# A change to a kernel

A Trainium2 kernel in raw Bass for eight cores. Each change is traced through the code before it is run; then its result is given, and at the end why.

## The inputs

From the reference program:

~~~python
D_MODEL = 1024
BATCH = 1
SEQ = 128
DEPTH = 1
DEC_BATCH = 1
DEC_SEQ = 2048
PAST_LEN = 256
GRID_W = 64
CHUNK = 128
D_A = 1024
H_A = 4
DH_A = D_A // H_A
D_B = 1024
G_B = 4
DG_B = D_B // G_B
N_IF = 2 * 2 * H_A
N_IN = 5 * D_A + N_IF + 3 * D_B + 2 * D_MODEL
EPS = 1e-6
kernel_name = "hybrid_mlstm_gmlp_diffusion_step"
_drawn_inputs = setup_inputs
def setup_inputs(seed: int = 0) -> dict:
    key = jax.random.key(seed)
    ks = jax.random.split(key, 20)
    nrm = lambda k, shape, s: jax.random.normal(k, shape, jnp.float32) * s
    f_bias = jnp.linspace(3.0, 6.0, H_A, dtype=jnp.float32)
    b_if = jnp.stack([nrm(ks[9], (DEPTH, 2, H_A), 0.1),
                      f_bias + nrm(ks[10], (DEPTH, 2, H_A), 0.1)], axis=2)
    return {
        "x_prompt": nrm(ks[0], (BATCH, SEQ, D_MODEL), 1.0),
        "x_sample": nrm(ks[1], (DEC_BATCH, DEC_SEQ, D_MODEL), 1.0),
        "c": nrm(ks[2], (DEC_BATCH, D_MODEL), 1.0),
        "state_C": nrm(ks[3], (DEC_BATCH, DEPTH, 2, H_A, DH_A, DH_A), 0.5),
        "state_n": nrm(ks[4], (DEC_BATCH, DEPTH, 2, H_A, DH_A), 0.5),
        "state_m": nrm(ks[5], (DEC_BATCH, DEPTH, 2, H_A), 1.0),
        "c_ctx": nrm(ks[6], (D_MODEL,), 1.0),
        "norm_g": 1.0 + nrm(ks[7], (DEPTH, D_MODEL), 0.02),
        "w_ada": nrm(ks[8], (DEPTH, D_MODEL, 3 * D_MODEL), 0.5 * D_MODEL ** -0.5),
        "b_ada": nrm(ks[11], (DEPTH, 3 * D_MODEL), 0.02),
        "w_in": nrm(ks[12], (DEPTH, D_MODEL, N_IN), D_MODEL ** -0.5),
        "b_if": b_if,
        "g_sgu": 1.0 + nrm(ks[13], (DEPTH, D_B), 0.02),
        "w_s": nrm(ks[14], (DEPTH, G_B, CHUNK, CHUNK), CHUNK ** -0.5),
        "b_s": 1.0 + nrm(ks[15], (DEPTH, G_B, CHUNK), 0.1),
        "w_proj_a": nrm(ks[16], (DEPTH, D_A, D_MODEL), D_A ** -0.5),
        "w_proj_b": nrm(ks[17], (DEPTH, D_B, D_MODEL), D_B ** -0.5),
        "w_out": nrm(ks[18], (DEPTH, D_MODEL, D_MODEL), D_MODEL ** -0.5),
        "norm_f": 1.0 + nrm(ks[19], (D_MODEL,), 0.02),
    }
def setup_inputs(seed=0):
    import zlib
    import numpy as np
    out = dict(_drawn_inputs(seed))
    spreads = {}
    factors = {'state_C': 8.0,
     'state_n': 4.378,
     'state_m': 6.591,
     'g_sgu': 8.0,
     'b_s': 4.942,
     'norm_f': 2.84}
    for name, (base, spread) in spreads.items():
        noise = np.random.default_rng([zlib.crc32(name.encode()), seed]).standard_normal(out[name].shape)
        drawn = base * np.exp(spread * noise) if base else spread * noise
        out[name] = __import__('jax').numpy.asarray(drawn.astype(out[name].dtype))
    for name, factor in factors.items():
        out[name] = (out[name] * factor).astype(out[name].dtype)
    return out
~~~

## The kernel

This version passes the check below. Parts that the changes do not touch are left out, as marked.

~~~python
from contextlib import ExitStack
import numpy as np
import concourse.bass as bass
from concourse import mybir
F32 = mybir.dt.float32
F32R = mybir.dt.float32r
ALU = mybir.AluOpType
ACT = mybir.ActivationFunctionType
AX = mybir.AxisListType
CORES = 8
P = 128
D = 1024
KT = D // P
H = 4
DH = D // H
# ... lines 16 to 18 left out
N_IF = 4 * H
LAT = 16
OWNC = LAT // CORES
OWN = OWNC * P
CTXO = P // CORES
TOK = CTXO + OWN
REM = LAT - OWNC
NCH = 1 + OWNC + REM
HO = TOK + P
NU = 2 + REM // 2
PAIRS = KT // 2
PER_PAIR = 4
MOD_UNITS = PAIRS * PER_PAIR
EPS = 1e-6
# ... lines 33 to 41 left out
PASSES = ((1, 0), (0, 1), (0, 0))
class Step:
    def __init__(self, kind, j, g, units, i):
        self.kind, self.j, self.g, self.units, self.i, self.p = kind, j, g, units, i, i % 2
def make_steps():
# ... lines 47 to 53 left out
    for kind, j in order:
        n = 4 if kind == "kv" else 2
        units = list(range(unit, unit + n))
# ... lines 57 to 60 left out
STEPS, UNITS = make_steps()
# ... lines 62 to 73 left out
FIRST_PART = [s for s in STEPS if FIRST["q"] <= s.i < FIRST["kv"]]
SPILL = {n: (OUT_TO[s.kind], (n - (s.kind in ("z", "zb"))) % 3) for n, s in enumerate(FIRST_PART) if s.kind in OUT_TO}
BY_ACT = ("q", "o", "u", "ga", "gb")
def spills_before(slot, n):
    return sum(m < n and at == slot for m, (_, at) in SPILL.items())
def staged_before(n, by_act):
    return sum((s.kind in BY_ACT) == by_act for s in FIRST_PART[:n])
HOOKS = {i: [] for i in range(len(STEPS) + 1)}
MID = {LATE + 5: [("mix", k) for k in range(4)]}
for _at, _name, _arg in [
        (5, "mix", 4), (5, "mix", 5), (5, "mix", 6), (5, "mix", 7), (6, "scores", 0), (7, "heads", 0), (8, "turn", 0), (8, "scores", 1), (9, "heads", 1),
        (10, "turn", 1), (10, "scores", 2), (10, "cscores", 0), (11, "heads", 2), (12, "turn", 2), (12, "scores", 3), (12, "cden", 0),
        (13, "heads", 3), (14, "turn", 3), (14, "cheads", 0), (15, "ckeys", 0), (16, "cstate", 0)]:
    HOOKS[LATE + _at].append((_name, _arg))
# ... lines 88 to 95 stand in the diff
_at = 0
for _name, _n in (("ident", P), ("ones", P), ("sum_parts", 2), ("b_ada", 3 * KT), ("norm_g", KT), ("upto", 2 * P), ("role", 2 * REM * H),
                  ("rolemask", 2 * REM * H), ("cmask", 2 * CTXO), ("cupto", 2 * CTXO), ("pair_if", N_IF), ("b_if", N_IF), ("m0", 2 * H),
                  ("g_sgu", KT), ("norm_f", KT)):
    CONST[_name] = (_at, _at + _n)
    _at += _n
N_CONST = _at
N_FIRST = CONST["norm_g"][1]
def build(nc):
# ... lines 105 to 129 left out
    def sem(name):
        return top.enter_context(nc.semaphore(name))
    def sb(stack, name, shape, dt=F32):
        return stack.enter_context(nc.sbuf_tensor(name, shape, dt))
    with top:
# ... lines 135 to 152 left out
        modT = sb(top, "modT", [P, 3 * KT, 2])
        modA = sb(top, "modA", [P, KT, 2])
        rcol = sb(top, "rcol", [P, 4 + 3])
        neghalf = sb(top, "neghalf", [P, 1])
# ... lines 157 to 171 left out
        ident, ones, pair_if, sum_parts = (const(n) for n in ("ident", "ones", "pair_if", "sum_parts"))
# ... lines 173 to 176 left out
        b_ada, norm_g, g_sgu, norm_f = (const(n) for n in ("b_ada", "norm_g", "g_sgu", "norm_f"))
# ... lines 178 to 219 left out
        yT, uz, yblo = same_place(late, ("yT", [P, KT, TOK], F32), ("uz", [P, KT, TOK], F32), ("yblo", [P, KT, TOK], F32R))
        mg_sum, mglo = raw_and_part(late, "mglo", [P, KT, TOK])
        ga_ring = [sb(late, f"ga_ring{s}", [P, 2, TOK]) for s in range(2)]
        haT, yalo = raw_and_part(late, "yalo", [P, KT, TOK])
        ybhi, mghi, vb = same_place(late, ("ybhi", [P, KT, TOK], F32R), ("mghi", [P, KT, TOK], F32R), ("vb", [P, OWNC + 1, D], F32))
# ... lines 225 to 236 left out
        zs = [sb(late, f"zs{s}", [P, 2, TOK]) for s in range(2)]
        vss = sb(late, "vss", [P, 2, OWNC + 1])
# ... lines 239 to 250 left out
        yacc = sb(late, "yacc", [P, 2, TOK])
# ... lines 252 to 254 left out
        xown = qT
        late.close()
        blk = [top.enter_context(nc.psum_tensor(f"blk{p}", [P, 2, 512], F32)) for p in range(2)]
        side01 = top.enter_context(nc.psum_tensor("side01", [P, 2, 512], F32))
        side2 = top.enter_context(nc.psum_tensor("side2", [P, 512], F32))
        side3 = top.enter_context(nc.psum_tensor("side3", [P, 512], F32))
        side = [side01[:, 0, :], side01[:, 1, :], side2[:, :], side3[:, :]]
# ... lines 262 to 264 left out
        w_hi, w_split, w_used = sem("w_hi"), sem("w_split"), sem("w_used")
# ... lines 266 to 284 left out
        late_loaded = {n: sem(f"late_{n}") for n in ("small", "q", "o", "u", "gb", "xown")}
# ... lines 286 to 298 left out
        y_made, ysq_made, y_step, ysum, ycol, yms, ypow, ydiag, ybcast, y_scaled, y_stored = (
            sem(n) for n in ("y_made", "ysq_made", "y_step", "ysum", "ycol", "yms", "ypow", "ydiag", "ybcast", "y_scaled", "y_stored"))
        y_half, y_weighted = sem("y_half"), sem("y_weighted")
        def w_raw(n):
            return wraw_end[:, :] if SLOT[n] == RING - 1 else wraw[:, SLOT[n], :]
        def w_part(r, n):
            if SLOT[n] == RING - 1:
                return (whi_end, wlo_end)[r][:, :]
            return (whi, wlo)[r][:, SLOT[n], :]
# ... lines 308 to 323 left out
        def roots(u):
            at = 2 * (u % 2) if u else 4
# ... lines 326 to 331 left out
        STEP_OF = [0, 1] + [3 + (u - 2) * 9 // 4 for u in range(2, NU)]
# ... lines 333 to 339 left out
        for n, (first, last) in enumerate(MODULATED):
            at = STEP_OF[last] + 3
# ... lines 342 to 350 left out
        GROUPED = [(0, 3, 1)] + [(3 + at, min(4, REM - at), 1 + min(at + 4, REM)) for at in range(0, REM, 4)]
# ... lines 352 to 367 left out
        def block_done(eng, s):
            if s.kind == "kv" and s.g < GROUPS - 1:
                eng.wait_ge(kv_done, s.j * (GROUPS - 1) + s.g + 1)
            else:
                eng.wait_ge(w_used, s.units[-1] + 1)
# ... lines 373 to 381 left out
        with nc.Block() as block:
            @block.sync
            def _(sp):
# ... lines 385 to 433 left out
                for f in range(0, KT, 2):
                    sp.wait_ge(y_scaled, f // 2 + 1)
                    sp.dma_start(y_out[:, f:f + 2, :], yT[:, f:f + 2, :]).then_inc(y_stored, 16)
                sp.wait_ge(y_stored, 16 * KT // 2)
            @block.gpsimd
            def _(pool):
                nc.gpsimd.memset(neghalf[:, :], -0.5).then_inc(half_made, 1)
# ... lines 441 to 443 left out
                def tree(u):
                    nonlocal steps_of_tree
                    pool.wait_ge(sq_done, u)
                    if u == 1:
                        sq = h_raw(0, 1)
                        part = [sq[:, 0:n, :] for n in (4, 2, 1)], [sq[:, n:2 * n, :] for n in (4, 2, 1)]
                    else:
                        sq = h_raw(0, u).rearrange("p c k t -> p c (k t)")
                        part = [sq[:, :, 0:n * P] for n in (4, 2, 1)], [sq[:, :, n * P:2 * n * P] for n in (4, 2, 1)]
# ... lines 453 to 460 left out
                def power(u):
                    pool.wait_ge(ms_done, u + 1)
                    if u:
                        nc.gpsimd.tensor_tensor(roots(u), roots(u), neghalf[:, 0:1].broadcast_to([P, len(token_tiles(u))]), ALU.pow).then_inc(pow_done, 1)
# ... lines 465 to 488 left out
                pool.wait_ge(w_used, STEPS[LAST_KV].units[-1] + 1)
# ... lines 490 to 494 left out
                def after(step):
                    pool.wait_ge(w_used, STEPS[LATE + step].units[-1] + 1)
# ... lines 497 to 509 left out
                nc.gpsimd.tensor_tensor(vss[:, 1, :], vss[:, 1, :], neghalf[:, 0:1].broadcast_to([P, OWNC + 1]),
                                        ALU.pow).then_inc(vpow_done, 1)
# ... lines 512 to 524 left out
                pool.dma_start(xown[:, :, :], x_own).then_inc(late_loaded["xown"], 16)
                y_steps = 0
                def sum_squares(j):
                    nonlocal y_steps
                    pool.wait_ge(ysq_made, j + 1)
                    op = nc.gpsimd.tensor_tensor(yacc[:, min(j, 1), :], zs[j % 2][:, 0, :], zs[j % 2][:, 1, :], ALU.add)
                    if j:
# ... lines 532 to 534 left out
                        op = nc.gpsimd.tensor_tensor(yacc[:, 0, :], yacc[:, 0, :], yacc[:, 1, :], ALU.add)
                    op.then_inc(ysum, 1)
                    pool.wait_ge(ysum, j + 1)
                for h in range(H):
                    if h < 2:
                        pool.wait_ge(mg32, h + 1)
                        pool.dma_start(ga_ring[h][:, :, :], own_d[3][:, 2 * h + 4:2 * h + 6, :]).then_inc(ga_loaded[h], 16)
                    if h == 3:
                        sum_squares(0)
                        sum_squares(1)
                    if h == 0:
# ... lines 546 to 554 stand in the diff
                def split(n):
                    act.wait_ge(w_loaded[SLOT[n]], 16 * SLOT[:n + 1].count(SLOT[n]))
                    nc.scalar.activation(w_part(0, n), w_raw(n), ACT.Copy).then_inc(w_hi, 1)
                def square(u):
                    act.wait_ge(x_loaded[u if u < 2 else 2 + u % 2], 16 if u < 2 else 32 * (u // 2))
                    nc.scalar.activation(h_raw(0, u), raw_x(u), ACT.Square).then_inc(sq_done if u else first_sq, 1)
                def modulate(n, half):
# ... lines 562 to 566 left out
                    for k in HALVES[half]:
                        h32 = hrem_raw[1][:, 2 * (first - 2):2 * (last - 1), k, :] if n else hown_raw[1][:, k, TOK:HO]
                        done = nc.scalar.activation(h32, h32, ACT.Identity, bias=modT[:, shift_of(k), r:r + 1], scale=modA[:, k, r:r + 1])
                    done.then_inc(h32_done, 1)
                def high(n, c):
                    act.wait_ge(h32_done, 2 * (n + 1))
                    nc.scalar.activation(chunk_part(0, c), chunk_raw(1, c), ACT.Copy).then_inc(hhi_done, 1)
                def high_pair(j):
                    act.wait_ge(pair32, j + 1)
                    two = slice(2 * j, 2 * j + 2)
                    nc.scalar.activation(hown[0][:, two, 0:TOK], hown_raw[1][:, two, 0:TOK], ACT.Copy).then_inc(pair_hi, 1)
                def evacuate(s):
                    b = blk[s.p]
                    n = s.i - FIRST["q"]
                    if s.kind in BY_ACT + ("z", "zb"):
                        block_done(act, s)
                        if spills_before(n % 3, n):
                            act.wait_ge(spilled[n % 3], 16 * spills_before(n % 3, n))
                        if s.kind in ("q", "u"):
                            nc.scalar.activation(stage[n % 3], b[:, :, 0:TOK], ACT.Copy,
                                                 scale=DH ** -0.5 if s.kind == "q" else 1.0).then_inc(stage_act, 1)
                        else:
                            nc.scalar.activation(stage[n % 3], b[:, :, 0:TOK], ACT.Sigmoid).then_inc(stage_act if s.kind in BY_ACT else z_sig, 1)
                    elif s.kind == "kv":
                        block_done(act, s)
                        for c in range(2):
                            m = chunk_number(s, c)
                            if m == 0:
                                act.wait_ge(chain, 22)
                            if m >= SLOTS:
                                act.wait_ge(own_done, (m - SLOTS) // 2 + 1)
                            nc.scalar.activation(kslot[m % SLOTS][0], b[:, c, 0:DH], ACT.Copy,
                                                 scale=ew[:, 2 * s.g + c, s.j:s.j + 1])
                            nc.scalar.activation(vslot[m % SLOTS][0][:, 0:DH], b[:, c, DH:2 * DH], ACT.Copy).then_inc(kv_hi, 1)
                    elif s.kind == "kT":
                        block_done(act, s)
                        nc.scalar.activation(kT[:, 2 * s.j:2 * s.j + 2, :], b[:, :, 0:NK], ACT.Copy).then_inc(kT_made, 1)
                    elif s.kind == "vb":
                        block_done(act, s)
                        cols = slice(s.j * DH, (s.j + 1) * DH)
                        nc.scalar.activation(vb[:, 0:2, cols], b[:, 0, :].rearrange("p (c n) -> p c n", c=2), ACT.Copy)
                        nc.scalar.activation(vb[:, 2, cols], b[:, 1, 0:DH], ACT.Copy).then_inc(vb_made, 1)
                    elif s.kind == "pa":
                        act.wait_ge(mg32, s.j + 1)
                        nc.scalar.activation(mghi[:, 2 * s.j:2 * s.j + 2, :], mg_sum[:, 2 * s.j:2 * s.j + 2, :], ACT.Copy).then_inc(mg_hi, 1)
                    elif s.kind == "out":
                        if s.j >= 2:
                            act.wait_ge(ysum, s.j - 1)
                        if s.j < 3:
# ... lines 616 to 624 stand in the diff
                        for d in range(2):
                            act.wait_ge(g_made, 2 * h + d + 1)
                            nc.scalar.activation(sc[:, d, :], Gb[:, d, :], ACT.Exp, bias=MS[:, d * H + h:d * H + h + 1],
                                                 scale=-1.0).then_inc(sc_made, 1)
                        for d in range(2):
                            act.wait_ge(arg_made, 2 * h + d + 1)
                            cut = P if d else 2 * P
                            for c, (lo, hi) in enumerate(((0, cut), (cut, 3 * P))):
                                last = nc.scalar.activation(pr[:, d, lo:hi], pr[:, d, lo:hi], ACT.Exp, bias=X[:, d, 1 + c, h:h + 1])
# ... lines 634 to 637 left out
                    elif name == "mix" and arg == KT - 1:
                        act.wait_ge(yb32, KT)
                        nc.scalar.activation(ybhi[:, :, :], uz[:, :, :], ACT.Copy).then_inc(yb_hi, 1)
                def high_ya(n):
                    lo, hi = YA_TILES[n]
                    act.wait_ge(ya32, n + 1)
                    nc.scalar.activation(yahi[:, lo:hi, :], haT[:, lo:hi, :], ACT.Copy).then_inc(ya_hi, 1)
# ... lines 645 to 655 left out
                nc.scalar.activation(few_if[0], wif, ACT.Copy).then_inc(wif_hi, 1)
# ... lines 657 to 663 left out
                for s in STEPS:
# ... lines 665 to 667 left out
                    if i == CH:
                        act.wait_ge(chain, 2)
                        nc.scalar.activation(AB, AB, ACT.Exp, scale=-1.0).then_inc(chain, 1)
# ... lines 671 to 676 left out
                    for at, n in enumerate(ahead(s)):
                        split(n)
                        if at == 0:
                            for u in SQUARED_AT[i]:
                                square(u)
                            for part in MODULATED_AT[i]:
                                modulate(*part)
                    for part in HIGH_AT[i]:
                        high(*part)
                    if i == LATE + 3:
                        act.wait_ge(em_arg, 1)
                        nc.scalar.activation(em[:, :, :, :], em[:, :, :, :], ACT.Exp, scale=-1.0).then_inc(em_made, 1)
                    if i == LATE + 4:
                        act.wait_ge(cem_arg, 1)
                        nc.scalar.activation(cem[:, :, :], cem[:, :, :], ACT.Exp, scale=-1.0).then_inc(cem_made, 1)
                    if i == FIRST["kT"]:
                        act.wait_ge(vb_made, 4)
                        for c in range(OWNC + 1):
                            if c:
                                act.wait_ge(vss_done, c)
# ... lines 697 to 707 stand in the diff
                def take(b):
                    if uses[b]:
                        pe.wait_ge(side_read[b], uses[b])
                    elif b < 2:
                        pe.wait_ge(s_made, H * GROUPS)
# ... lines 713 to 717 left out
                    return side[b]
                def full(inst, b):
                    inst.then_inc(side_full[b], 1)
                def mod_products(m):
                    j, uu = m // PER_PAIR, m % PER_PAIR
                    pe.wait_ge(m_loaded[m], 16)
                    if uu == 0 and j >= 2:
                        pe.wait_ge(rows_taken, j - 1)
                    half, cols = uu % 2, slice((uu // 2) * DH, (uu // 2 + 1) * DH)
                    for k in range(4):
                        q = 32 * k
                        last = nc.tensor.matmul(blk[1][q:q + 32, j % 2, cols], csil[:, 4 * half + k, :], w_mod_at(m)[:, k * DH:(k + 1) * DH],
                                                start=(half == 0), stop=(half == 1), tile_position=(0, q))
                    last.then_inc(m_used, 1)
                def first_products(s, K):
                    uu, k = K // 4, K % 4
                    n = s.units[uu]
                    for f in range(2):
                        for q, (l, r) in enumerate(PASSES):
# ... lines 737 to 752 stand in the diff
                        pe.wait_ge(*block_read(STEPS[s.i - 2]))
                    if s.kind == "kv":
                        if s.j == 0:
                            pe.wait_ge(h_ready, 1 + 2 * s.g + 2)
                        for uu, n in enumerate(s.units):
                            if s.g == 0:
                                pe.wait_ge(w_split, n + 1)
                            for c in range(2):
                                for k in range(2):
                                    K = 2 * uu + k
                                    for q, (l, r) in enumerate(PASSES):
                                        last = nc.tensor.matmul(b[:, c, :], hrem[l][:, 2 * s.g + c, K, :],
                                                                w_part(r, n)[:, k * 512:(k + 1) * 512],
                                                                start=(K == 0 and q == 0), stop=(K == KT - 1 and q == 2))
                            if s.g == GROUPS - 1 and uu < 3:
                                last.then_inc(w_used, 1)
                        last.then_inc(w_used if s.g == GROUPS - 1 else kv_done, 1)
                    elif s.kind in ("v", "vb"):
                        for c in range(OWNC + 1):
                            lo = CTXO + c * P
                            out = b[:, c // 2, (c % 2) * DH:(c % 2 + 1) * DH]
                            for uu, n in enumerate(s.units):
                                pe.wait_ge(w_split, n + 1)
                                for k in range(4):
                                    K = 4 * uu + k
                                    for q, (l, r) in enumerate(PASSES):
                                        last = nc.tensor.matmul(out, hown[l][:, K, lo:lo + P], w_part(r, n)[:, k * DH:(k + 1) * DH],
                                                                start=(K == 0 and q == 0), stop=(K == KT - 1 and q == 2))
                                if c == OWNC:
                                    last.then_inc(w_used, 1)
                            if c == 0:
                                for name, arg in MID.get(s.i, []):
                                    hook(name, arg)
                    else:
                        src, lo, hi = {"kT": (hown, CTXO, HO), "pb": ((ybhi, yblo), 0, TOK), "pa": ((yahi, yalo), 0, TOK),
                                       "out": ((mghi, mglo), 0, TOK)}.get(s.kind, (hown, 0, TOK))
# ... lines 789 to 795 stand in the diff
                            if uu:
                                for u in between:
                                    spread(u)
                            for f in range(2):
                                for k in range(4):
                                    K = 4 * uu + k
                                    if s.kind == "pa" and s.j == 0 and f == 0 and K in [lo for lo, _ in YA_TILES]:
                                        pe.wait_ge(ya_made, [lo for lo, _ in YA_TILES].index(K) + 1)
                                    if s.kind == "out" and s.j == 0 and f == 0 and K % 2 == 0:
                                        pe.wait_ge(mg_made, K // 2 + 1)
                                    for q, (l, r) in enumerate(PASSES):
                                        last = nc.tensor.matmul(b[:, f, 0:hi - lo], w_part(l, n)[:, k * DH + f * P:k * DH + (f + 1) * P],
                                                                src[r][:, K, lo:hi], start=(K == 0 and q == 0), stop=(K == KT - 1 and q == 2))
# ... lines 809 to 815 left out
                def sum_squares(u):
# ... lines 817 to 822 left out
                    bank = norm_bank(u)
                    for t, (lo, hi) in enumerate(token_tiles(u)):
                        part = h_raw(0, u)[:, t, 0, :] if u >= 2 else h_raw(0, u)[:, 0, lo:hi]
                        last = nc.tensor.matmul(bank[0:hi - lo, t:t + 1], part, ones[:, 0:1], start=True, stop=True)
                    last.then_inc(ss_done, 1)
                def spread(u):
                    pe.wait_ge(diag_done, u + 1)
                    bank = norm_bank(u)
# ... lines 831 to 834 left out
                def gates(n):
                    first, chunks, units = GROUPED[n]
                    w = chunks * P
                    if n == 0:
                        pe.wait_ge(h_ready, units)
                        pe.wait_ge(wif_split, 1)
                        pe.wait_ge(mod_made, PAIRS)
                        for K in range(KT):
                            at = 2 * N_IF * K
# ... lines 844 to 855 left out
                def turn_gates(n):
                    first, chunks, _ = GROUPED[n]
# ... lines 858 to 999 left out
                pe.wait_ge(w_split, 1)
# ... lines 1001 to 1003 left out
                for K in range(1, KT):
                    if K % 2 == 0:
                        pe.wait_ge(pair_ready, K // 2 + 1)
                    if K == 4:
                        last.then_inc(w_used, 1)
                        pe.wait_ge(w_split, 2)
                    last = first_products(q0, K)
                last.then_inc(w_used, 1)
                for s in STEPS:
# ... lines 1013 to 1030 left out
                    if i == CH + 1:
                        pe.wait_ge(chain, 14)
                        nc.tensor.transpose(side[3][0:4 * H, 0:P], MX[:, :], ident).then_inc(chain, 1)
                    if i == CH + 2:
                        pe.wait_ge(chain, 17)
                        nc.tensor.matmul(side[3][:, P:P + 4 * H], ones[0:4 * H, :], mrow[:, 1:1 + 4 * H], start=True, stop=True).then_inc(chain, 1)
# ... lines 1037 to 1039 left out
                    if i == t0:
                        own_state(STEPS[i - 1])
                        out = take(3)
                        for d in range(2):
                            for c in range(OWNC):
                                last = nc.tensor.transpose(out[0:H, d * OWN + c * P:d * OWN + (c + 1) * P], X[:, d, 1 + c, :], ident)
                        full(last, 3)
                    if i == t0 + 2:
                        out = take(3)
                        pe.wait_ge(cm_made, 1)
                        for d in range(2):
                            for c in range(OWNC):
                                last = nc.tensor.transpose(out[:, (d * OWNC + c) * H:(d * OWNC + c + 1) * H], CM[:, d, c * P:(c + 1) * P], ident[0:H, 0:H])
                        full(last, 3)
                        out = take(2)
                        full(nc.tensor.transpose(out[:, 0:P], cA[:, :, :].rearrange("p d t -> p (d t)"), ident), 2)
                    if i == t0 + 3:
                        out = take(3)
                        pe.wait_ge(cg_made, 1)
                        nc.tensor.matmul(out[:, 0:P], ones, cdiag[:, :], start=True, stop=True)
# ... lines 1060 to 1077 stand in the diff
                chained = 0
                def then(inst):
                    nonlocal chained
                    chained += 1
                    inst.then_inc(dve_step, 1)
                    dve.wait_ge(dve_step, chained)
# ... lines 1084 to 1086 left out
                def filled(b):
                    uses[b] += 1
                    dve.wait_ge(side_full[b], uses[b])
                    return side[b]
                def split(n):
                    dve.wait_ge(w_hi, n + 1)
                    nc.vector.tensor_tensor(w_part(1, n), w_raw(n), w_part(0, n).bitcast(F32), ALU.subtract).then_inc(w_split, 1)
                def mean_square(u):
                    dve.wait_ge(ss_done, u + 1)
                    bank = norm_bank(u)
                    if u:
                        nc.vector.tensor_scalar(roots(u), bank[:, 0:len(token_tiles(u))], 1.0 / D, EPS, ALU.mult, ALU.add).then_inc(ms_done, 1)
# ... lines 1099 to 1111 left out
                def scale(u):
                    dve.wait_ge(bcast_done, u + 1)
                    bank = norm_bank(u)
# ... lines 1115 to 1119 left out
                def first_squares():
                    sq = h_raw(0, 0)
                    dve.wait_ge(first_sq, 1)
                    for n, half in enumerate((4, 2, 1)):
                        nc.vector.tensor_tensor(sq[:, 0:half, :], sq[:, 0:half, :], sq[:, half:2 * half, :], ALU.add).then_inc(first_tree, 1)
                        dve.wait_ge(first_tree, n + 1)
                def take_rows(j):
# ... lines 1127 to 1129 left out
                    nc.vector.tensor_copy(mod_rows[:, j % 2, :], blk[1][:, j % 2, :]).then_inc(rows_taken, 1)
                def make_mod(j):
                    four, two = slice(4 * j, 4 * j + 4), slice(2 * j, 2 * j + 2)
# ... lines 1133 to 1135 left out
                    nc.vector.scalar_tensor_tensor(out=modA[:, two, :], in0=modT[:, 4 * j + 2:4 * j + 4, :], scalar=1.0,
                                                   in1=norm_g[:, two].unsqueeze(2).broadcast_to([P, 2, 2]),
                                                   op0=ALU.add, op1=ALU.mult).then_inc(mod_made, 1)
# ... lines 1139 to 1148 left out
                def low_pair(j):
                    two = slice(2 * j, 2 * j + 2)
# ... lines 1151 to 1158 left out
                def evacuate(s):
                    b = blk[s.p]
                    two = slice(2 * s.j, 2 * s.j + 2)
                    if s.kind in ("z", "zb"):
                        n = s.i - FIRST["q"]
                        dve.wait_ge(z_sig, sum(t.kind in ("z", "zb") for t in FIRST_PART[:n + 1]))
                        dve.wait_ge(*block_read(STEPS[s.i - 1]))
                        then(nc.vector.tensor_tensor(stage[n % 3], stage[n % 3], b[:, :, 0:TOK], ALU.mult))
                        nc.vector.tensor_tensor(stage[(n - 1) % 3], stage[(n - 1) % 3], stage[n % 3], ALU.mult).then_inc(stage_dve, 1)
                    elif s.kind == "kv":
                        for c in range(2):
# ... lines 1170 to 1173 left out
                            nc.vector.tensor_tensor(vslot[m % SLOTS][1][:, 0:DH], b[:, c, DH:2 * DH],
                                                    vslot[m % SLOTS][0][:, 0:DH].bitcast(F32), ALU.subtract).then_inc(kv_lo, 1)
                    elif s.kind == "v":
                        block_done(dve, s)
                        nc.vector.tensor_copy(vN[:, 0:2, s.j, 0:DH], b[:, 0, :].rearrange("p (c n) -> p c n", c=2))
                        nc.vector.tensor_copy(vN[:, 2, s.j, 0:DH], b[:, 1, 0:DH]).then_inc(v_made, 1)
                    elif s.kind == "pb":
                        block_done(dve, s)
                        if s.j == 0:
                            dve.wait_ge(late_loaded["gb"], 16)
                        nc.vector.tensor_tensor(mg_sum[:, two, :], mg_sum[:, two, :], b[:, :, 0:TOK], ALU.mult).then_inc(pb_made, 1)
                    elif s.kind == "pa":
                        block_done(dve, s)
                        ga = ga_ring[s.j % 2][:, :, :]
                        dve.wait_ge(ga_loaded[s.j % 2], 16 * (s.j // 2 + 1))
                        then(nc.vector.tensor_tensor(ga, ga, b[:, :, 0:TOK], ALU.mult))
                        if s.j == 0:
# ... lines 1191 to 1212 stand in the diff
                    nc.vector.tensor_tensor(mglo[:, two, :], mg_sum[:, two, :], mghi[:, two, :].bitcast(F32), ALU.subtract).then_inc(mg_made, 1)
                def state_start(h):
                    dve.wait_ge(s_loaded[h % 2], 16 * (h // 2 + 1))
                    for d in range(2):
                        last = nc.vector.tensor_scalar(state[h % 2][:, d, :, :], state[h % 2][:, d, :, :],
                                                       EXs[:, d * H + h:d * H + h + 1], None, ALU.mult)
                    last.then_inc(s_init, 1)
                def state_add(s):
# ... lines 1221 to 1230 left out
                    nc.vector.scalar_tensor_tensor(out=st[:, 1, :, :], in0=side01[:, :, 0:DE], scalar=role[:, 1, 2 * s.g, 0:1],
                                                   in1=st[:, 1, :, :], op0=ALU.mult, op1=ALU.add).then_inc(s_made, 1)
# ... lines 1233 to 1274 left out
                def chain_maxima():
                    dve.wait_ge(chain, 15)
                    link(nc.vector.tensor_reduce(mrow[:, 0:1], side[3][0:4 * H, 0:P], AX.X, ALU.max), 16)
                    nc.vector.tensor_scalar(mrow[:, 1:1 + 4 * H], ident[0:4 * H, 0:4 * H], mrow[:, 0:1], None, ALU.mult).then_inc(chain, 1)
# ... lines 1279 to 1286 left out
                def chain_slots():
# ... lines 1288 to 1293 left out
                    nc.vector.tensor_tensor(ew[:, :, :], EXr[:, 0, :, :], EXr[:, 1, :, :], ALU.add).then_inc(chain, 1)
# ... lines 1295 to 1318 left out
                def own_stabilisers():
# ... lines 1320 to 1325 left out
                    nc.vector.tensor_tensor(em[:, :, :, :], em[:, :, :, :], BT[:, 0, :, 1:1 + OWNC, :], ALU.add).then_inc(em_arg, 1)
# ... lines 1327 to 1329 left out
                    nc.vector.tensor_scalar(cdiag[:, :], ident, cgm[:, 0:1], None, ALU.mult).then_inc(cg_made, 1)
                def context_stabilisers():
# ... lines 1332 to 1334 left out
                    nc.vector.tensor_tensor(flat, cG[:, :, :].rearrange("p d t -> p (d t)"), got[:, P:2 * P], ALU.add).then_inc(cem_arg, 1)
# ... lines 1336 to 1346 left out
                def hook(name, arg):
# ... lines 1348 to 1374 left out
                    elif name == "heads":
# ... lines 1376 to 1380 left out
                        for t in range(OWNC):
                            nc.vector.tensor_scalar(hn[:, t, :], nums[2 * t][:, 0:DH], den[:, 2 * t, 0:1], None, ALU.mult).then_inc(side_read[2 * t], 1)
                        for t in range(OWNC):
                            dve.wait_ge(side_read[2 * t], uses[2 * t])
                            nc.vector.scalar_tensor_tensor(out=hn[:, t, :], in0=nums[2 * t + 1][:, 0:DH], scalar=den[:, 2 * t + 1, 0:1],
                                                           in1=hn[:, t, :], op0=ALU.mult, op1=ALU.add).then_inc(side_read[2 * t + 1], 1)
# ... lines 1387 to 1396 left out
                    elif name == "mix":
# ... lines 1398 to 1403 left out
                        nc.vector.scalar_tensor_tensor(out=mixt, in0=got[:, 0:TOK], scalar=g_sgu[:, k:k + 1], in1=bsr[:, k // HT, :],
                                                       op0=ALU.mult, op1=ALU.add).then_inc(side_read[k % 4], 1)
# ... lines 1406 to 1422 left out
                    elif name == "cden":
# ... lines 1424 to 1432 left out
                        nc.vector.tensor_tensor(cps[:, :, :], cP[:, 0:H, :], cP[:, H:2 * H, :], ALU.add).then_inc(cps_made, 1)
                    elif name == "cheads":
                        nc.vector.tensor_tensor(haT[:, :, 0:CTXO], filled(3)[:, 0:KT * CTXO].rearrange("p (k t) -> p k t", k=KT),
                                                gateA[:, :, 0:CTXO], ALU.mult).then_inc(side_read[3], 1)
# ... lines 1437 to 1444 left out
                    elif name == "gate_turn":
                        parts = filled(2)[:, 0:2 * KT].rearrange("p (k j) -> p k j", j=2)
                        nc.vector.tensor_tensor(modT[:, 2 * KT:, :], parts, b_ada[:, 2 * KT:].unsqueeze(2).broadcast_to([P, KT, 2]),
                                                ALU.add).then_inc(side_read[2], 1)
# ... lines 1449 to 1462 left out
                def low_ya(n):
                    lo, hi = YA_TILES[n]
                    dve.sem_inc(ya32, 1)
                    dve.wait_ge(ya_hi, n + 1)
                    nc.vector.tensor_tensor(yalo[:, lo:hi, :], haT[:, lo:hi, :], yahi[:, lo:hi, :].bitcast(F32), ALU.subtract).then_inc(ya_made, 1)
# ... lines 1468 to 1500 left out
                for s in STEPS:
# ... lines 1502 to 1508 left out
                    for n in GATES_AT[i - 1] if i else []:
# ... lines 1510 to 1514 left out
                        nc.vector.tensor_copy(if_rows[0:parts, 0:w], side[1][0:parts, 0:w]).then_inc(rows_copied, 1)
# ... lines 1516 to 1545 left out
                    for k, n in enumerate(ahead(s)):
# ... lines 1547 to 1550 left out
                    for u in SCALED_AT[i]:
                        scale(u)
                    if i == FIRST["kv"]:
                        chain_slots()
                    for c in LOW_AT[i]:
                        low(c)
                    if i == LATE + 4:
                        dve.wait_ge(vss_done, OWNC + 1)
# ... lines 1559 to 1578 stand in the diff
def head_order(core):
    return [(core // 2 + h) % H for h in range(H)]
def by_head(w, lo, axis, order):
    at = lo + (np.array(order)[:, None] * DH + np.arange(DH)).ravel()
    return np.take(w, at, axis=axis)
def lay_units(w_in, w_pa, w_pb, w_out, order):
# ... lines 1585 to 1589 left out
    for s in STEPS:
        if s.g:
            continue
        if s.kind == "kv":
            t = np.concatenate([tiles(mine["kT"], s.j * DH, DH), tiles(mine["v"], s.j * DH, DH)], axis=2)
# ... lines 1595 to 1605 left out
        for uu in range(PER_PAIR):
# ... lines 1607 to 1621 left out
    before = np.arange(REM) < core * OWNC
# ... lines 1623 to 1628 left out
def kernel(x_prompt, x_sample, c, state_C, state_n, state_m, c_ctx, norm_g, w_ada, b_ada, w_in, b_if,
# ... lines 1630 to 1655 left out
    in_maps, units = [], {}
    for core in range(CORES):
        order = head_order(core)
        if core % 2 == 0:
            units = {"w_units": lay_units(f(w_in)[0], f(w_proj_a)[0], f(w_proj_b)[0], f(w_out)[0], order)}
# ... lines 1661 to 1688 left out
~~~

## The check

Each version is built for the chip and then run in the instruction-level simulator with its race detector on. The run must end, and the outputs must be finite and agree with the reference within bounds. A version can fail by a data race, a semaphore race, a deadlock, NaN or inf, wrong values, a read of memory that it has not written, or a refusal by the build. The simulator fills memory that was never written with NaN and refuses most reads of bytes that still belong to an earlier tile.

## Change 1, to the kernel above

~~~diff
--- before.py
+++ after.py
@@ -88,8 +88,9 @@
 HOOKS[LAST_KV - 2].append(("gate_half", 0))
 HOOKS[LAST_KV - 1].append(("gate_half", 1))
 HOOKS[LAST_KV].append(("gate_turn", 0))
-Y_TILES = ((0, P), (P, 2 * P), (2 * P, TOK))
+Y_TILES = ((0, CTXO), (CTXO, CTXO + P), (CTXO + P, TOK))
 Y_BANKS = (2, 0, 1)
+Y_PARTS = ((0, CTXO + P, (0, 1)), (CTXO + P, TOK, (2,)))
 YA_AFTER = (("cheads", 0),)
 YA_TILES = ((0, 8),)
 CONST = {}
@@ -546,9 +547,12 @@
                         pool.wait_ge(cst_copied, 1)
                         pool.dma_start(state_out, Sh[0][:, :, :, :]).then_inc(cst_stored, 16)
                 sum_squares(2)
-                pool.wait_ge(yms, 1)
-                nc.gpsimd.tensor_tensor(vss[:, 0, 0:2], vss[:, 0, 0:2], neghalf[:, 0:1].broadcast_to([P, 2]), ALU.pow)
-                nc.gpsimd.tensor_tensor(vss[0:CTXO, 0, 2:3], vss[0:CTXO, 0, 2:3], neghalf[0:CTXO, 0:1], ALU.pow).then_inc(ypow, 1)
+                for part, (_, _, at) in enumerate(Y_PARTS):
+                    pool.wait_ge(yms, part + 1)
+                    for t in at:
+                        w = Y_TILES[t][1] - Y_TILES[t][0]
+                        last = nc.gpsimd.tensor_tensor(vss[0:w, 0, t:t + 1], vss[0:w, 0, t:t + 1], neghalf[0:w, 0:1], ALU.pow)
+                    last.then_inc(ypow, 1)
                 pool.wait_ge(cst_stored, 16)
             @block.scalar
             def _(act):
@@ -616,9 +620,23 @@
                             act.wait_ge(y_made, s.j + 1)
                             nc.scalar.activation(zs[s.j % 2][:, :, :], yT[:, 2 * s.j:2 * s.j + 2, :], ACT.Square).then_inc(ysq_made, 1)
                         else:
-                            for f in range(2):
-                                act.wait_ge(y_made, s.j + f + 1)
-                                nc.scalar.activation(zs[1][:, f, :], yT[:, 2 * s.j + f, :], ACT.Square).then_inc(ysq_made, 1)
+                            n = 0
+                            for lo, hi, _ in Y_PARTS:
+                                for f in range(2):
+                                    act.wait_ge(y_made, s.j + n + 1)
+                                    nc.scalar.activation(zs[1][:, f, lo:hi], yT[:, 2 * s.j + f, lo:hi], ACT.Square).then_inc(ysq_made, 1)
+                                    for ft in ((0, 1), (2, 3, 4), (5,), ())[n]:
+                                        if ft == 0:
+                                            act.wait_ge(ysq_made, 3)
+                                        weighted(ft)
+                                    n += 1
+                            act.wait_ge(ysq_made, 7)
+                            weighted(6)
+                            weighted(7)
+                def weighted(ft):
+                    last = nc.scalar.activation(yT[:, ft, :], yT[:, ft, :], ACT.Copy, scale=norm_f[:, ft:ft + 1])
+                    if ft % 2:
+                        last.then_inc(y_weighted, 1)
                 def hook(name, arg):
                     if name == "scores":
                         h = arg
@@ -697,11 +715,6 @@
                             nc.scalar.activation(wss[:, :, :].rearrange("p g t -> p (g t)")[:, 0:D], vb[:, c, :], ACT.Square,
                                                  accum_out=vss[:, 0, c:c + 1]).then_inc(vss_done, 1)
                 evacuate(STEPS[-1])
-                act.wait_ge(ysq_made, 5)
-                for ft in range(KT):
-                    last = nc.scalar.activation(yT[:, ft, :], yT[:, ft, :], ACT.Copy, scale=norm_f[:, ft:ft + 1])
-                    if ft % 2:
-                        last.then_inc(y_weighted, 1)
             @block.tensor
             def _(pe):
                 uses = [0] * 4
@@ -737,16 +750,34 @@
                             last = nc.tensor.matmul(blk[s.p][:, f, 0:TOK], w_part(l, n)[:, k * DH + f * P:k * DH + (f + 1) * P],
                                                     hown[r][:, K, 0:TOK], start=(K == 0 and q == 0), stop=(K == KT - 1 and q == 2))
                     return last
-                def last_products(s):
-                    for f in range(2):
-                        for uu, n in enumerate(s.units):
-                            pe.wait_ge(w_split, n + 1)
-                            for k in range(4):
-                                K = 4 * uu + k
-                                for q, (l, r) in enumerate(PASSES):
-                                    last = nc.tensor.matmul(blk[s.p][:, f, 0:TOK], w_part(l, n)[:, k * DH + f * P:k * DH + (f + 1) * P],
-                                                            (mghi, mglo)[r][:, K, :], start=(K == 0 and q == 0), stop=(K == KT - 1 and q == 2))
-                        last.then_inc(y_half, 1)
+                def last_products(s, part, f):
+                    lo, hi, _ = Y_PARTS[part]
+                    if part:
+                        pe.wait_ge(y_made, 3)
+                    for uu, n in enumerate(s.units):
+                        pe.wait_ge(w_split, n + 1)
+                        for k in range(4):
+                            K = 4 * uu + k
+                            for q, (l, r) in enumerate(PASSES):
+                                last = nc.tensor.matmul(blk[(s.p, 1 - s.p)[part]][:, f, lo:hi], w_part(l, n)[:, k * DH + f * P:k * DH + (f + 1) * P],
+                                                        (mghi, mglo)[r][:, K, lo:hi], start=(K == 0 and q == 0), stop=(K == KT - 1 and q == 2))
+                    last.then_inc(y_half, 1)
+                def norm_sums(part):
+                    if part == 0:
+                        pe.wait_ge(ysum, 3)
+                    for n, squares in enumerate((yacc[:, 0, :], zs[1][:, 0, :], zs[1][:, 1, :])):
+                        if n:
+                            pe.wait_ge(ysq_made, 3 + 2 * part + n)
+                        for t in Y_PARTS[part][2]:
+                            lo, hi = Y_TILES[t]
+                            last = nc.tensor.matmul(sums[t][0:hi - lo, 0:1], squares[:, lo:hi], ones[:, 0:1], start=(n == 0), stop=(n == 2))
+                    last.then_inc(ycol, 1)
+                def norm_spread(part):
+                    pe.wait_ge(ydiag, part + 1)
+                    for t in Y_PARTS[part][2]:
+                        lo, hi = Y_TILES[t]
+                        last = nc.tensor.matmul(side[part][:, P + lo:P + hi], ones[0:hi - lo, :], yacc[0:hi - lo, 1, lo:hi], start=True, stop=True)
+                    last.then_inc(ybcast, 1)
                 def block_products(s, between):
                     b = blk[s.p]
                     if s.i >= 2:
@@ -789,7 +820,6 @@
                         if s.kind == "pb" and s.j == 0:
                             pe.wait_ge(yb_made, 1)
                         if s is STEPS[-1]:
-                            last_products(s)
                             return
                         for uu, n in enumerate(s.units):
                             pe.wait_ge(w_split, n + 1)
@@ -1060,18 +1090,16 @@
                         full(nc.tensor.matmul(out[:, P:2 * P], ones, cB[:, :, :].rearrange("p d t -> p (d t)"), start=True, stop=True), 3)
                     for name, arg in HOOKS[i]:
                         hook(name, arg)
+                end = STEPS[-1]
+                last_products(end, 0, 0)
+                last_products(end, 0, 1)
+                last_products(end, 1, 0)
                 sums = [take(b) for b in Y_BANKS]
-                pe.wait_ge(ysum, 3)
-                for n, part in enumerate((yacc[:, 0, :], zs[1][:, 0, :], zs[1][:, 1, :])):
-                    if n:
-                        pe.wait_ge(ysq_made, 3 + n)
-                    for t, (lo, hi) in enumerate(Y_TILES):
-                        last = nc.tensor.matmul(sums[t][0:hi - lo, 0:1], part[:, lo:hi], ones[:, 0:1], start=(n == 0), stop=(n == 2))
-                last.then_inc(ycol, 1)
-                pe.wait_ge(ydiag, 1)
-                for t, (lo, hi) in enumerate(Y_TILES):
-                    last = nc.tensor.matmul(sums[0][:, P + lo:P + hi], ones[0:hi - lo, :], yacc[0:hi - lo, 1, lo:hi], start=True, stop=True)
-                last.then_inc(ybcast, 1)
+                norm_sums(0)
+                last_products(end, 1, 1)
+                norm_sums(1)
+                norm_spread(0)
+                norm_spread(1)
             @block.vector
             def _(dve):
                 uses = [0] * 4
@@ -1191,22 +1219,44 @@
                             dve.wait_ge(pb_made, 4)
                         nc.vector.tensor_tensor(mg_sum[:, two, :], mg_sum[:, two, :], ga, ALU.add).then_inc(mg32, 1)
                     elif s.kind == "out":
-                        if s.j < 3:
-                            block_done(dve, s)
+                        block_done(dve, s)
                         if s.j == 0:
                             dve.wait_ge(late_loaded["xown"], 16)
                         for f in range(2):
-                            ft = 2 * s.j + f
-                            if s.j == 3:
-                                dve.wait_ge(y_half, f + 1)
-                            for lo, hi, j in ((0, CTXO, 0), (CTXO, TOK, 1)):
-                                last = nc.vector.scalar_tensor_tensor(out=yT[:, ft, lo:hi], in0=b[:, f, lo:hi],
-                                                                      scalar=modT[:, 2 * KT + ft, j:j + 1], in1=xown[:, ft, lo:hi],
-                                                                      op0=ALU.mult, op1=ALU.add)
-                            if s.j == 3:
-                                last.then_inc(y_made, 1)
-                        if s.j < 3:
-                            last.then_inc(y_made, 1)
+                            last = y_tile(s, f, 0, TOK, b)
+                        last.then_inc(y_made, 1)
+                def y_tile(s, f, start, end, bank):
+                    ft = 2 * s.j + f
+                    for lo, hi, j in ((0, CTXO, 0), (CTXO, TOK, 1)):
+                        lo, hi = max(lo, start), min(hi, end)
+                        if lo < hi:
+                            last = nc.vector.scalar_tensor_tensor(out=yT[:, ft, lo:hi], in0=bank[:, f, lo:hi],
+                                                                  scalar=modT[:, 2 * KT + ft, j:j + 1], in1=xown[:, ft, lo:hi],
+                                                                  op0=ALU.mult, op1=ALU.add)
+                    return last
+                def last_tile(part, f):
+                    dve.wait_ge(y_half, 2 * part + f + 1)
+                    y_tile(STEPS[-1], f, *Y_PARTS[part][:2], blk[(STEPS[-1].p, 1 - STEPS[-1].p)[part]]).then_inc(y_made, 1)
+                def norm_means(part):
+                    dve.wait_ge(ycol, part + 1)
+                    for t in Y_PARTS[part][2]:
+                        w = Y_TILES[t][1] - Y_TILES[t][0]
+                        last = nc.vector.tensor_scalar(vss[0:w, 0, t:t + 1], side[Y_BANKS[t]][0:w, 0:1], 1.0 / D, EPS, ALU.mult, ALU.add)
+                    last.then_inc(yms, 1)
+                def norm_diagonal(part):
+                    dve.wait_ge(ypow, part + 1)
+                    for t in Y_PARTS[part][2]:
+                        lo, hi = Y_TILES[t]
+                        last = nc.vector.tensor_scalar(yacc[0:hi - lo, 1, lo:hi], ident[0:hi - lo, 0:hi - lo], vss[0:hi - lo, 0, t:t + 1], None, ALU.mult)
+                    last.then_inc(ydiag, 1)
+                def norm_scale(part, n):
+                    lo, hi, _ = Y_PARTS[part]
+                    two = yT[:, 2 * n:2 * n + 2, lo:hi]
+                    dve.wait_ge(ybcast, part + 1)
+                    dve.wait_ge(y_weighted, n + 1)
+                    op = nc.vector.tensor_tensor(two, two, side[part][:, P + lo:P + hi].unsqueeze(1).broadcast_to([P, 2, hi - lo]), ALU.mult)
+                    if part:
+                        op.then_inc(y_scaled, 1)
                 def merged_low(s):
                     two = slice(2 * s.j, 2 * s.j + 2)
                     dve.wait_ge(mg_hi, s.j + 1)
@@ -1559,20 +1609,20 @@
                         nc.vector.tensor_scalar(vss[:, 1, :], vss[:, 0, :], 1.0 / D, EPS, ALU.mult, ALU.add).then_inc(vms_done, 1)
                     for name, arg in MID.get(i, []):
                         hook(name, arg)
-                evacuate(STEPS[-1])
-                dve.wait_ge(ycol, 1)
-                for t, (lo, hi) in enumerate(Y_TILES):
-                    last = nc.vector.tensor_scalar(vss[0:hi - lo, 0, t:t + 1], side[Y_BANKS[t]][0:hi - lo, 0:1], 1.0 / D, EPS, ALU.mult, ALU.add)
-                last.then_inc(yms, 1)
-                dve.wait_ge(ypow, 1)
-                for t, (lo, hi) in enumerate(Y_TILES):
-                    last = nc.vector.tensor_scalar(yacc[0:hi - lo, 1, lo:hi], ident[0:hi - lo, 0:hi - lo], vss[0:hi - lo, 0, t:t + 1], None, ALU.mult)
-                last.then_inc(ydiag, 1)
-                dve.wait_ge(ybcast, 1)
+                last_tile(0, 0)
+                last_tile(0, 1)
+                last_tile(1, 0)
+                norm_means(0)
+                last_tile(1, 1)
+                norm_diagonal(0)
+                norm_means(1)
+                norm_scale(0, 0)
+                norm_scale(0, 1)
+                norm_diagonal(1)
+                norm_scale(0, 2)
+                norm_scale(0, 3)
                 for n in range(KT // 2):
-                    two = yT[:, 2 * n:2 * n + 2, :]
-                    dve.wait_ge(y_weighted, n + 1)
-                    nc.vector.tensor_tensor(two, two, side[Y_BANKS[0]][:, P:P + TOK].unsqueeze(1).broadcast_to([P, 2, TOK]), ALU.mult).then_inc(y_scaled, 1)
+                    norm_scale(1, n)
         return nc
 def tiles(w, lo, n):
     return w[:, lo:lo + n].reshape(KT, P, n).transpose(1, 0, 2)
~~~

### Trace

1. Hunks in order.
- Constants: `Y_TILES` becomes (0,16), (16,144), (144,272), since CTXO=16, P=128 and TOK=272. `Y_PARTS` is new: part 0 is columns 0:144 with tiles 0 and 1, part 1 is 144:272 with tile 2.
- Pool: the pow on `vss` runs per part, with waits `yms` 1, 2 and incs `ypow` 1, 2.
- Scalar: the j=3 squares go into `zs[1]` in four pieces, with `weighted(ft)` on `yT` interleaved. The old tail loop is removed, with its wait `ysq_made` 5.
- Tensor: `last_products` takes a part and f, and part 1 goes to `blk[1 - s.p]`. `norm_sums` and `norm_spread` run per part. The call moves out of `block_products` to after the step loop.
- Vector: `y_tile`, `last_tile`, `norm_means`, `norm_diagonal` and `norm_scale` are new, and the tail is reordered.

2. Tiles against tensors. The tile widths are 16, 128 and 128, all at most 128 partitions for `sums[t][0:hi - lo, 0:1]`. `vss` is [P,2,3], so t=2 fits. `yacc[0:w,1,lo:hi]` reaches column 272 of TOK. `side[1][:, P+144:P+272]` is 272:400, inside the 512 fp32 of a bank.

3. Does the PE overwrite `blk` while it is still read? `block_products(STEPS[-1])` still runs `pe.wait_ge(*block_read(STEPS[s.i - 2]))` before it returns, so `blk[s.p]` is guarded for part 0. `blk[1 - s.p]` last held out j=2, whose only printed reader is the DVE; that evacuation ends with `last.then_inc(y_made, 1)`, the third. `if part: pe.wait_ge(y_made, 3)` closes it.

4. Bank conflicts in the last block. f selects a whole 2 KiB bank.
- While the DVE reads `blk[p][:,0]`, the PE writes `blk[p][:,1]`.
- While the DVE reads `blk[p][:,1]`, the PE writes `blk[1-p][:,0]`.
- While the DVE reads `blk[1-p][:,0]`, the PE writes side banks or `blk[1-p][:,1]`.
Each read waits on its own `y_half`: 1, 2, 3, 4 from `2 * part + f + 1`, and the PE increments them in the order (0,0), (0,1), (1,0), (1,1). MATMULs complete in program order by the Trainium skill's TensorE page, so these counts are sound.

5. Do the accumulation flags survive the split? Each group has start at K=0,q=0 and stop at K=7,q=2, and owns its bank. The PSUM page of the Trainium skill says a first matmul clears the bits of the whole bank. Parts 0 and 1 are in different tensors, so neither clears the other. The interleaved `norm_sums(0)` writes `side2` and `side0` only.

6. Operands of the moved products. `mghi`/`mglo` were waited for through `mg_made` for K 0,2,4,6 in out j=0. Each call waits `w_split` for both units. No printed engine stages newer units over the last slots. `last_products` incremented no `w_used` before, so no such increment is lost. HOOKS and loop work at the last index now precede the products. The printed hook at the highest LATE offset is LATE+16, while cheads at LATE+14 precedes four pa and four out steps, so no printed hook needs the old order.

7. DVE tiles. `y_tile(..., 0, 144)`: first trip (0,16) with modulation j=0, second (16,144) with j=1. For (144,272): the first trip gives lo=144, hi=16 and is skipped, the second gives (144,272) with j=1. `last` is set in both cases. For j<3 both ranges run whole. `y_made` goes 1,2,3, then 4,5,6,7.

8. Scalar squares. At j=3 `act.wait_ge(ysum, 2)` covers the Pool's read of `zs[1]` for j=1.
- n=0: wait `y_made` 4, square [f=0, 0:144], `ysq_made` 4, then weighted 0 and 1.
- n=1: wait 5, square f=1, `ysq_made` 5, then weighted 2, 3, 4.
- n=2: wait 6, square f=0 144:272, `ysq_made` 6, then weighted 5.
- n=3: wait 7, `ysq_made` 7, no weighting.
- After `act.wait_ge(ysq_made, 7)`: weighted 6 and 7.
The tuple has four entries, so index 3 is legal. The assignment n=0 replaces a value no longer needed in this branch.

9. Could `weighted` overwrite a `yT` tile before its square has read it? Tiles 0 to 5 were squared in j=0..2; the wait `ysq_made` 3 comes before ft 0. Tiles 6 and 7 wait for 7. The DVE writes of tiles 6 and 7 are covered by `y_made` 7. Odd ft give `y_weighted` 1,2,3,4. The replaced wait of 5 is covered by 3 and 7.

10. `norm_sums(0)`: `ysum` 3, then `ysq_made` 4 and 5. It reads `zs[1]` 0:144, while ACT may be writing 144:272; these are disjoint. `norm_sums(1)`: 3+2+1=6 and 7, exactly the later pieces. `yacc[:,0,:]` stays unwritten after `ysum` 3.

11. Can the tail deadlock? `ysum` 3 needs only `ysq_made` 3. The DVE issues tiles (0,0), (0,1), (1,0) before waiting `ycol` 1; the PE needs `ysq_made` 5, hence `y_made` 5, already given. The PE then makes `y_half` 4, the DVE `y_made` 7, and ACT `ysq_made` 7. `norm_sums(1)` gives `ycol` 2. The PE reaches `norm_spread(0)`, whose `ydiag` 1 needs `ypow` 1, needing `yms` 1: all issued earlier. `norm_scale(0,0)` and `(0,1)` need `ybcast` 1 and `y_weighted` 2. `norm_diagonal(1)` needs `ypow` 2 from `yms` 2, which `norm_means(1)` issued before. No cycle exists.

12. Side banks. `take` is called for 2, 0, 1 and keeps its `side_read` waits. `sums` is assigned before the closure runs. `norm_means(0)` reads side2 and side0 while the PE works in side1 or `blk`. `norm_spread(0)` rewrites side0 only after `ydiag` 1, which follows the means through `yms` and `ypow`. `norm_scale(0,*)` reads side0 while `norm_spread(1)` writes side1, a different bank; `ydiag` 2 follows the read of side1 by `norm_means(1)`.

13. Small operands. Pool pow on `vss[0:w,0,t:t+1]` and `neghalf[0:w,0:1]` is all SBUF. For t=0 only partitions 0:16 are computed, and `norm_diagonal` reads only those. The Pool works on column 0 or 1 while the DVE writes column 2. The diagonal blocks for tiles 0 and 1 are separate regions of `yacc[:,1,:]`; its older Pool contents were consumed by `ysum` 3. Each spread reads exactly the block written. `norm_scale` takes one PSUM tensor input.

14. Does the store see part 0? `y_scaled` is incremented only by `norm_scale(1, n)`, n=0..3, giving 4. All `norm_scale(0, *)` precede these on the strict-FIFO Vector queue. The DVE page says the next op starts only after the pipe empties, though that is not a read fence for a same-engine successor; here the successor touches disjoint columns, and the DMA waits on the later op's completion. Every column of each pair is scaled once. The store of pair f waits f//2+1.

15. The arithmetic is unchanged: the same sums of squares, the same mean and pow, with weighting before scaling. The riskiest new access is part 1 writing `blk[1 - s.p]`, closed by `pe.wait_ge(y_made, 3)`; next is the unsignalled part-0 scaling, closed by the later `y_scaled` increment. No fault remains from the printed lines, so a pass is the forecast.

Verdict before the run: it passes the check (chance of passing: 88 in 100).

### Result

The version passed the check. It also gave the right result on a Trainium2 chip.

## Why change 1 passed

A near version failed with a data race:

~~~text
PsumBankConflict: PSUM bank conflict (core 0): PE WRITE(blk1) and the earlier DVE READ(blk1) both use PSUM bank 2, partitions 0-31, and nothing orders them: the earlier instruction is DVE instruction #665 and engine PE is only synchronized with DVE instructions through #659.
[cut]
~~~

From that version to this one (the hunks that bear on the fault; one other is left out):

~~~diff
--- before.py
+++ after.py
@@ -751,5 +751,8 @@
                                                     hown[r][:, K, 0:TOK], start=(K == 0 and q == 0), stop=(K == KT - 1 and q == 2))
                     return last
-                def last_products(s, lo, hi, f):
+                def last_products(s, part, f):
+                    lo, hi, _ = Y_PARTS[part]
+                    if part:
+                        pe.wait_ge(y_made, 3)
                     for uu, n in enumerate(s.units):
                         pe.wait_ge(w_split, n + 1)
@@ -757,5 +760,5 @@
                             K = 4 * uu + k
                             for q, (l, r) in enumerate(PASSES):
-                                last = nc.tensor.matmul(blk[s.p][:, f, lo:hi], w_part(l, n)[:, k * DH + f * P:k * DH + (f + 1) * P],
+                                last = nc.tensor.matmul(blk[(s.p, 1 - s.p)[part]][:, f, lo:hi], w_part(l, n)[:, k * DH + f * P:k * DH + (f + 1) * P],
                                                         (mghi, mglo)[r][:, K, lo:hi], start=(K == 0 and q == 0), stop=(K == KT - 1 and q == 2))
                     last.then_inc(y_half, 1)
@@ -1222,12 +1224,12 @@
                             dve.wait_ge(late_loaded["xown"], 16)
                         for f in range(2):
-                            last = y_tile(s, f, 0, TOK)
+                            last = y_tile(s, f, 0, TOK, b)
                         last.then_inc(y_made, 1)
-                def y_tile(s, f, start, end):
+                def y_tile(s, f, start, end, bank):
                     ft = 2 * s.j + f
                     for lo, hi, j in ((0, CTXO, 0), (CTXO, TOK, 1)):
                         lo, hi = max(lo, start), min(hi, end)
                         if lo < hi:
-                            last = nc.vector.scalar_tensor_tensor(out=yT[:, ft, lo:hi], in0=blk[s.p][:, f, lo:hi],
+                            last = nc.vector.scalar_tensor_tensor(out=yT[:, ft, lo:hi], in0=bank[:, f, lo:hi],
                                                                   scalar=modT[:, 2 * KT + ft, j:j + 1], in1=xown[:, ft, lo:hi],
                                                                   op0=ALU.mult, op1=ALU.add)
@@ -1235,5 +1237,5 @@
                 def last_tile(part, f):
                     dve.wait_ge(y_half, 2 * part + f + 1)
-                    y_tile(STEPS[-1], f, *Y_PARTS[part][:2]).then_inc(y_made, 1)
+                    y_tile(STEPS[-1], f, *Y_PARTS[part][:2], blk[(STEPS[-1].p, 1 - STEPS[-1].p)[part]]).then_inc(y_made, 1)
                 def norm_means(part):
                     dve.wait_ge(ycol, part + 1)
~~~

The weakest place is the product of part 1, f=0. The PE issues it right after part 0's two halves, while the DVE may still be reading part 0, f=0, in `last_tile(0, 0)`.

The near version wrote both parts to `blk[s.p]`, so this product's columns 144:272 fell in the bank where the DVE was reading columns 0:144. Nothing made the PE wait for that read. The message says this: PE WRITE(blk1) against DVE READ(blk1), PSUM bank 2, with the PE synchronized only through #659 while the read is #665. That #665 is `last_tile(0, 0)` is likely; the message does not name it.

This version sends part 1 to `blk[(s.p, 1 - s.p)[part]]`, and `last_tile` picks its bank the same way. The other buffer's last printed reader is the DVE at out j=2, whose final op is `last.then_inc(y_made, 1)`, the third. `pe.wait_ge(y_made, 3)` orders the PE after it. Each DVE read waits for its own `y_half`, 1 to 4.

The deciding rule is from the PSUM page: two engines must be kept apart per bank and quadrant, and disjoint columns do not help. The message confirms that the checker applies it to a bank and partitions.

The trace in hindsight. The forecast was right. Steps 3 and 4 decided it.

Step 11 is false in "needs only `ysq_made` 3": on Pool's queue `sum_squares(2)` also stands behind the `mg32` waits and `pool.wait_ge(cst_copied, 1)`.

Step 14 is false in "the next op starts only after the pipe empties": the VectorE page adds that an op that is not held starts earlier. The strict FIFO and the wait on the later completion carry that step.

Step 13 is false in "The Pool works on column 0 or 1 while the DVE writes column 2": `norm_diagonal(0)` waits for `ypow` 1 before `norm_means(1)` writes column 2, so the Pool has finished columns 0 and 1 by then. The access is safe all the same.

Step 3 rested on the left-out `block_read`. Step 6 rested on the left-out step order and staging lines.

The pass settles those doubts for the simulator. The chip run gave the right result, though it does not show that the unsignalled part-0 scaling is always ordered.

To carry over. When a PSUM result is split into column parts so that one engine reads the first while the PE computes the next, check that the parts lie in different banks or that the PE waits for the read. For a borrowed bank, find its last reader and the wait that covers it.
